# A change to a kernel

A Trainium2 kernel in Tile. Each change is traced through the code before it is run; then its result is given, and at the end why.

## The inputs

From the reference program:

~~~python
D_MODEL = 2048
BATCH = 1
SEQ = 512
DEPTH = 2
N_META = 16
GRID_W = 64
EPS = 1e-5
N_EVEN = (DEPTH + 1) // 2
N_ODD = DEPTH // 2
SSD_HEAD_DIM = 64
SSD_WIDTH = D_MODEL
SSD_HEADS = SSD_WIDTH // SSD_HEAD_DIM
SSD_GROUPS = 8
SSD_STATE = 128
SSD_GN = SSD_GROUPS * SSD_STATE
SSD_CONV = 5
SSD_CONV_CH = SSD_WIDTH + 2 * SSD_GN
CHUNK = 128
CONV_WIDTH = D_MODEL
CONV_KERNEL = 31
IN_E_SIZES = (SSD_WIDTH,
              SSD_WIDTH,
              SSD_GN,
              SSD_GN,
              SSD_HEADS,
              SSD_HEADS,
              CONV_WIDTH,
              CONV_WIDTH,
              CONV_WIDTH)
IN_E = sum(IN_E_SIZES)
OUT_E = SSD_WIDTH + CONV_WIDTH
NA_HEAD_DIM = 64
NA_WIDTH = D_MODEL
NA_HEADS = NA_WIDTH // NA_HEAD_DIM
NA_KH = 8
NA_KW = 16
IN_O = 4 * NA_WIDTH
kernel_name = "hybrid_ssd_conformer_natten_encoder"
_drawn_inputs = setup_inputs
def setup_inputs(seed: int = 0) -> dict:
    key = jax.random.key(seed)
    ks = jax.random.split(key, 24)
    f32 = jnp.float32
    ne, no = N_EVEN, N_ODD
    def nrm(k, shape, scale):
        return jax.random.normal(k, shape, f32) * scale
    dt0 = jnp.exp(jax.random.uniform(ks[6], (ne, 2, SSD_HEADS), f32, math.log(1e-3), math.log(1e-1)))
    return {
        "x": nrm(ks[0], (BATCH, SEQ, D_MODEL), 1.0),
        "meta_tokens": nrm(ks[1], (N_META, D_MODEL), 1.0),
        "e_norm_g": 1.0 + nrm(ks[2], (ne, D_MODEL), 0.02),
        "e_w_in": nrm(ks[3], (ne, D_MODEL, IN_E), D_MODEL ** -0.5),
        "e_conv_w": nrm(ks[4], (ne, SSD_CONV, SSD_CONV_CH), SSD_CONV ** -0.5),
        "e_conv_b": nrm(ks[5], (ne, SSD_CONV_CH), 0.02),
        "e_dt_bias": dt0 + jnp.log(-jnp.expm1(-dt0)),
        "e_A_log": jnp.log(jax.random.uniform(ks[7], (ne, 2, SSD_HEADS), f32, 1.0, 16.0)),
        "e_D": 1.0 + nrm(ks[8], (ne, SSD_HEADS), 0.1),
        "e_ssd_norm_g": 1.0 + nrm(ks[9], (ne, SSD_WIDTH), 0.02),
        "e_dw_w": nrm(ks[10], (ne, CONV_KERNEL, CONV_WIDTH), CONV_KERNEL ** -0.5),
        "e_dw_b": nrm(ks[11], (ne, CONV_WIDTH), 0.02),
        "e_ln_g": 1.0 + nrm(ks[12], (ne, CONV_WIDTH), 0.02),
        "e_ln_b": nrm(ks[13], (ne, CONV_WIDTH), 0.02),
        "e_w_out": nrm(ks[14], (ne, OUT_E, D_MODEL), OUT_E ** -0.5),
        "o_norm_g": 1.0 + nrm(ks[15], (no, D_MODEL), 0.02),
        "o_w_in": nrm(ks[16], (no, D_MODEL, IN_O), D_MODEL ** -0.5),
        "o_rpb": nrm(ks[17], (no, NA_HEADS, 2 * NA_KH - 1, 2 * NA_KW - 1), 0.1),
        "o_w_out": nrm(ks[18], (no, NA_WIDTH, D_MODEL), NA_WIDTH ** -0.5),
        "final_norm_g": 1.0 + nrm(ks[19], (D_MODEL,), 0.02),
    }
def setup_inputs(seed=0):
    import zlib
    import numpy as np
    out = dict(_drawn_inputs(seed))
    spreads = {}
    factors = {'e_norm_g': 3.063,
     'e_conv_b': 2.984,
     'e_ssd_norm_g': 4.989,
     'e_dw_b': 7.484,
     'e_ln_g': 8.0,
     'e_ln_b': 8.0,
     'o_norm_g': 8.0,
     'o_rpb': 8.0,
     'final_norm_g': 24.731,
     'e_D': 27.845}
    for name, (base, spread) in spreads.items():
        noise = np.random.default_rng([zlib.crc32(name.encode()), seed]).standard_normal(out[name].shape)
        drawn = base * np.exp(spread * noise) if base else spread * noise
        out[name] = __import__('jax').numpy.asarray(drawn.astype(out[name].dtype))
    for name, factor in factors.items():
        out[name] = (out[name] * factor).astype(out[name].dtype)
    return out
~~~

## The kernel

This version passes the check below. Parts that the changes do not touch are left out, as marked.

~~~python
from collections import deque
from contextlib import ExitStack
import numpy as np
import concourse.bacc as bacc
import concourse.bass as bass
import concourse.tile as tile
from concourse import mybir
from concourse._compat import with_exitstack
from concourse.bass_utils import run_bass_kernel_spmd
F32 = mybir.dt.float32
F32R = mybir.dt.float32r
AF = mybir.ActivationFunctionType
ALU = mybir.AluOpType
P = 128
D = 2048
KT = D // P
KH = KT // 2
NM = 16
S = 512
L = NM + S
HL = L // 2
GW = 64
# ... lines 23 to 26 left out
HD = 64
CH = 88
NC = L // CH
NH = 32
KC = 31
KW = 16
# ... lines 33 to 35 left out
RUN = 7 * 31 + 32 + 16
SOFF = tuple(16 * w - WIN0[w] + 7 * 31 + 31 for w in range(NWIN))
NK = GR * WC + NM
WIN = ((0, 208, ((0, 0, 8), (80, 8, 16)), 64), (64, NK, ((16, 0, WC),), 0), (208, NK, ((0, 0, WC),), 256), (336, 208, ((0, 8, 16), (144, 24, 8)), 128))
# ... lines 40 to 42 left out
for _n, _w in (("eg", 16), ("cw", 160), ("cb", 32), ("sg", 16), ("dw", 16 * KC), ("db", 16),
               ("lg", 16), ("lb", 16), ("og", 16), ("fg", 16), ("dd", 16), ("dtb", 1), ("al", 1)):
# ... lines 45 to 47 left out
SB_, CB_ = 7000, 6000
ORD = (5, 1, 2, 6, 7, 3, 4)
BANK = {5: "c", 1: "a", 2: "b", 6: "a", 7: "e", 3: "c", 4: "e"}
ORDF = (1, 2, 3, 6, 7, 5, 4)
BANKF = {1: "a", 2: "b", 3: "c", 6: "a", 7: "e", 5: "f", 4: "e"}
ORDT = (1, 2, 6, 7, 4, 5, 3)
BANKT = {1: "a", 2: "b", 6: "a", 7: "e", 4: "f", 5: "c", 3: "d"}
ORDL = (4, 2, 3, 1, 7, 5, 6)
BANKL = {4: "e", 2: "b", 3: "d", 1: "a", 7: "f", 5: "c", 6: "a"}
# ... lines 57 to 62 stand in the diff
NRES = 4
SMB = 5
POB = 1
ZLAG = 1
SBB = 2
CON = {}
_o = 0
for _n, _w in (("id", 128), ("sel", 64), ("mu", CH), ("ml", CH), ("am", NWIN * WC), ("one", 128)):
    CON[_n] = (_o, _o + _w)
# ... lines 72 to 74 left out
def hybrid_encoder(ctx: ExitStack, tc: tile.TileContext, hT, win, wdt, wout, oin, oout, par, con,
# ... lines 76 to 78 left out
    cp = ctx.enter_context(tc.tile_pool(name="cp", bufs=1))
    ring = ctx.enter_context(tc.tile_pool(name="ring", bufs=16))
    wp = ctx.enter_context(tc.tile_pool(name="wp", bufs=3))
    tp = ctx.enter_context(tc.tile_pool(name="tp", bufs=2))
    dr = ctx.enter_context(tc.tile_pool(name="dr", bufs=1, space=bass.MemoryType.DRAM))
    pstack = ctx.enter_context(ExitStack())
    psp = [pstack.enter_context(tc.tile_pool(name="pp", bufs=2, space=bass.MemoryType.PSUM))]
# ... lines 86 to 89 left out
    def pool(**kw):
        return tc.tile_pool(reuse_waits="tile", **kw)
    def pr(n, a=0, b=None):
        lo, hi = PAR[n]
        return prm[:, lo + a:(hi if b is None else lo + b)]
    def cn(n):
        lo, hi = CON[n]
        return cst[:, lo:hi]
    ident = cn("id")
    ones = cn("one")
# ... lines 100 to 105 stand in the diff
    t4_d = dr.tile([KH, P, HL], F32, name="t4_d")
    h1_d = dr.tile([KT, P, L], F32, name="h1_d")
    o_d = dr.tile([KT, P, S], F32, name="o_d")
# ... lines 109 to 124 stand in the diff
    panels += [oout[m] for m in range(2 * NORMF)]
    panels += [(oout[2 * j], oout[2 * j + 1], 3 if j == NORMF else 2 * (j == KT // 2 - 1)) for j in range(NORMF, KT // 2)]
    halves = deque()
    todo = deque()
    pend = deque()
    AHEAD = 3
    wx = [None, None]
    def load(a, hf, pool=None, tag="raw", bufs=3):
        raw = (pool or wp).tile([P, KH, a.shape[2]], F32, name=tag, tag=tag, bufs=bufs)
        nc.sync.dma_start(raw, a[:, hf * KH:(hf + 1) * KH, :])
        return raw
    class Entry:
        def __init__(self, get, issue=None, post=None):
            self.get, self.issue, self.post, self.issued = get, issue, post, False
# ... lines 139 to 142 left out
    def block_ops(pa, pb, last=False):
        s = {}
        def start():
            s["y"] = load(pb, 0, wx[0], "wy", 2)
            nc.gpsimd.dma_start(s["y"], pb[:, KH:, :], accum_op=ALU.add)
# ... lines 148 to 152 left out
        def second():
            s["d"] = load(pb, 1)
            return s["y"]
        def both():
            keep("a", pa, 0)
            return keep("b", pa, 1, wx[0], "wb", 1)
        def two():
            s["z"] = wx[0].tile([P, KH, P], F32, name="wy", tag="wy", bufs=2)
# ... lines 161 to 217 left out
        raw, post = pend.popleft()
        M = raw.shape[2]
        wh = wp.tile([P, KH, M], F32R, name="wh", tag="wh")
# ... lines 221 to 230 left out
    def sproj(bt, evac, n=HL, order=ORD, bank=BANK, hook=None, mid=None):
        while len(halves) < AHEAD and (todo or pend):
            fetch()()
        banks = {}
        for i, b in enumerate(order):
            wh, wl, M = halves.popleft()
            new = bank[b] not in banks
            if new:
                banks[bank[b]] = wx[1].tile([P, 512], F32, name="pb", tag="pb")[:, :n]
            hs, ls, lo = bt[b]
            o = banks[bank[b]]
            for k in range(KH):
                for j, (w, u) in enumerate(((wh, hs[k]), (wh, ls[k]), (wl, hs[k]))):
                    nc.tensor.matmul(o, w[:, k, :], u[:, lo:lo + n], start=(new and k == 0 and j == 0),
                                     stop=(k == KH - 1 and j == 2), skip_group_check=not new)
                if mid and k == KH // 2:
                    mid(b)
            evac(b, o, banks)
            if pend:
                fetch()()
            if hook:
                hook(i)
    def proj(hs, ls, lo=0, N=HL):
        nb = 1 if N > HL else 2
        while len(halves) < AHEAD and (todo or pend):
            fetch()()
        ps = None
        for hf in range(2):
            wh, wl, M = halves.popleft()
            if ps is None:
                ps = psp[0].tile([P, nb, 512], F32, name="ps", tag="ps")
            for k in range(KH):
                kk = hf * KH + k
                for j, (w, u) in enumerate(((wh, hs[kk]), (wh, ls[kk]), (wl, hs[kk]))):
                    for n in range(nb):
                        nc.tensor.matmul(ps[:M, n, :N], w[:, k, :], u[:, lo + n * N:lo + (n + 1) * N],
                                         start=(kk == 0 and j == 0), stop=(kk == KT - 1 and j == 2))
            if pend:
                fetch()()
        return ps[:M, 0, :N] if nb == 1 else ps[:M, :, :N]
    def rtiles():
        hs = [ring.tile([P, L], F32R, name="rh", tag="rh") for _ in range(1)]
        ls = [ring.tile([P, L], F32R, name="rl", tag="rl") for _ in range(1)]
        return hs[0], ls[0]
    def split(src, g=None, n=L):
# ... lines 276 to 283 left out
    def colsum(acc, pool, tag):
        ps = pool.tile([P, 2, 512], F32, name="cs", tag=tag)
        for i in range(2):
            for j, a in enumerate(acc):
                nc.tensor.matmul(ps[:, i, :HL], ones, a[:, i * HL:(i + 1) * HL], start=(j == 0), stop=(j == len(acc) - 1))
        return ps[:, :, :HL]
    def rstd_row(acc, n, cw, pool, tag, dst=None, nb=2, mid=None):
        m = n // cw
        ps = pool.tile([P, nb, 512], F32, name="cs", tag=tag)
        acc = acc if isinstance(acc, list) else [acc]
        for j in range(m):
            for i, a in enumerate(acc):
                nc.tensor.matmul(ps[:cw, 0, j:j + 1], a[:, j * cw:(j + 1) * cw], ones[:, 0:1],
                                 start=(i == 0), stop=(i == len(acc) - 1))
        if mid:
            mid()
        r = tp.tile([P, 8], F32, name="r8", tag="r8", bufs=2)
        nc.vector.tensor_scalar(r[:cw, :m], ps[:cw, 0, :m], 1.0 / D, EPS, op0=ALU.mult, op1=ALU.add)
        nc.scalar.activation(r[:cw, :m], r[:cw, :m], AF.Sqrt)
        nc.vector.reciprocal(r[:cw, :m], r[:cw, :m])
        hn = m // 2
        rows = [pool.tile([P, nb, 512], F32, name="cr", tag=tag) for _ in range(2 // nb)]
        for j in range(m):
            i = j // hn
            nc.tensor.matmul(rows[i // nb][:, i % nb, (j % hn) * cw:(j % hn + 1) * cw], r[:cw, j:j + 1].to_broadcast([cw, P]),
                             ident[:cw, :cw], start=True, stop=True)
        rows = [t[:, :, :hn * cw] for t in rows]
        if dst is not None:
            for i, t in enumerate(rows):
                nc.vector.tensor_copy(h2(dst)[:, i * nb:(i + 1) * nb], t)
        return rows[0]
    rs0 = cp.tile([P, L], F32, name="rs0")
    rsa = cp.tile([P, L], F32, name="rsa")
    spare = [cp.tile([P, L + NM], F32, name=n) for n in ("accl", "accy")]
    accl, accy = (t[:, :L] for t in spare)
    bgs = deque()
    bgc = deque()
    def pump(q, budget):
        while budget > 0 and q:
            try:
# ... lines 324 to 329 stand in the diff
        psb = c0.enter_context(tc.tile_pool(name="psb", bufs=1, space=bass.MemoryType.PSUM))
        sp = c0.enter_context(tc.tile_pool(name="sp", bufs=1))
        dp = c0.enter_context(tc.tile_pool(name="dp", bufs=1))
        us, ls = [], []
        raws = []
        nc.gpsimd.memset(rs0[:, 0:1], 1.0)
        nc.scalar.activation(rs0[:, 0:1], rs0[:, 0:1], AF.Sqrt)
        first_x = sp.tile([P, 2, L], F32, name="hraw", tag="T", bufs=2)
        wd0 = load(wdt, 0)
        nc.sync.dma_start(first_x[:, 0], hT[0])
        wd1 = load(wdt, 1)
        todo.popleft()
        todo.popleft()
        todo.extendleft([Entry(lambda: wd1), Entry(lambda: wd0)])
        fetch()()
        for tag, n, bufs in (("T", 2, 2), ("T", 2, 2), ("cq", 2, 2), ("cq", 2, 2), ("xb", 4, 1), ("pv", 4, 1)):
            t = first_x if not raws else sp.tile([P, n, L], F32, name="hraw", tag=tag, bufs=bufs)
            for i in range(n):
                k = len(raws)
                if k:
                    nc.sync.dma_start(t[:, i], hT[k])
                raws.append(t[:, i])
# ... lines 352 to 355 left out
        for k in range(KT):
            h, l = split(raws[k], pr("eg", k, k + 1))
            us.append(h)
            ls.append(l)
        rs0h = h2(rs0)
        def squares(lo, hi):
            for k in range(lo, hi):
                ac, raw = (accy, accl)[k % 2], raws[k]
                nc.scalar.activation(ac if k < 2 else raw, raw, AF.Square)
# ... lines 365 to 373 left out
        xpi = [0]
        def conv5(ps, ct, tag, bufs):
            x = xp[xpi[0] % 2]
            xpi[0] += 1
            nc.vector.tensor_tensor(h2(x[:, 2:L + 2]), ps, rs0h, op=ALU.mult)
            o = sp.tile([P, L], F32, name="cv", tag=tag, bufs=bufs)
            wv = lambda j: pr("cw", 5 * ct + j, 5 * ct + j + 1)
            nc.scalar.activation(o, x[:, 2:L + 2], AF.Identity, bias=pr("cb", ct, ct + 1), scale=wv(2))
            for j in (0, 1, 3, 4):
# ... lines 383 to 407 stand in the diff
        first_b = []
        def first_glu():
            nc.vector.tensor_tensor(sg0, sg0, rs0, op=ALU.mult)
            nc.scalar.activation(sg0, sg0, AF.Sigmoid)
            nc.vector.tensor_tensor(sg0, sg0, rs0, op=ALU.mult)
            u = gp.tile([P, L + KC - 1], F32, name="up", tag="up", bufs=3)
            pads(u)
            nc.vector.tensor_tensor(h2(u[:, 15:L + 15]), pv0, h2(sg0), op=ALU.mult)
            bgc.append(conv31(0, u))
        sg0 = gp.tile([P, L], F32, name="sg", tag="sig", bufs=1)
        v0 = sp.tile([P, L], F32, name="v0", tag="xs", bufs=4)
        ps = proj(us, ls)
        nc.scalar.activation(h2(v0)[:J], ps, AF.Copy)
        squares(0, 8)
        ps = proj(us, ls)
        nc.scalar.activation(h2(sg0), ps, AF.Copy)
        squares(8, KT)
        pp0 = []
        rstd_row([accl, accy], L, CH, psb, "big", rs0, mid=lambda: pp0.append(proj(us, ls)))
        pv0 = pp0[0]
        pb0 = proj(us, ls)
        t4 = [sp.tile([P, 2, L], F32, name=f"dt{i}", tag=tg, bufs=2) for i, tg in enumerate(("T", "T", "cq", "cq"))]
        v, e, w, z, la, fc, wd, dexp = [t4[i // 2][:J, i % 2] for i in range(8)]
        first_glu()
        first_b.append(conv5(pb0, 16, "bT", 1))
        nc.vector.tensor_tensor(v, v0[:J], rs0[:J], op=ALU.mult)
        nc.vector.tensor_scalar_add(v, v, pr("dtb")[:J])
        nc.scalar.activation(e, v, AF.Abs)
        nc.scalar.activation(e, e, AF.Exp, scale=-1.0)
# ... lines 437 to 451 left out
        tc.keep_in_program_order(nc.scalar.activation(av, pr("al")[:J], AF.Exp))
# ... lines 453 to 455 left out
        nc.gpsimd.memset(rf[:, ::CH], 0.0)
# ... lines 457 to 478 left out
        for nm, src in (("fcol", fc), ("dcol", dt), ("wcol", wd)):
            pt = psb.tile([P, 512], F32, name="pt", tag="sm", bufs=2)
# ... lines 481 to 486 left out
        def ssd(g, bT, cT, xs, zs):
# ... lines 488 to 501 left out
            for c in range(NC):
                pt = psb.tile([P, 512], F32, name="pt", tag="sm", bufs=2)
# ... lines 504 to 513 left out
                st = psb.tile([P, 512], F32, name="st", tag="sm", bufs=2)
# ... lines 515 to 528 left out
            for i in range(2):
                gs, cs = [], []
                for j in range(2):
                    hl = 2 * i + j
                    hd = HPG * g + hl
                    T = sp.tile([CH, 2, L], F32, name="T", tag="T", bufs=2)
# ... lines 535 to 547 left out
                    nc.vector.tensor_tensor(cq[:, 1, :L - CH], cq[:, 1, :L - CH], cT[:, :L - CH], op=ALU.mult)
                    yield 1050
                    for d in range(2):
                        for c in range(NC):
                            sl = slice(c * CH, (c + 1) * CH)
                            nc.scalar.activation(T[:, d, sl], T[:, d, sl], AF.Copy, scale=dcol[:, c, d, hd:hd + 1])
                        nc.vector.tensor_tensor(T[:, d], T[:, d], cbs[d], op=ALU.mult)
                    yield 1900
                    nc.vector.tensor_tensor(T[:, 0], T[:, 0], T[:, 1], op=ALU.add)
                    yield 650
                    gs.append(T)
                    cs.append(cq)
                py = psb.tile([P, 2, 512], F32, name="py", tag="big")
                for c in range(NC):
                    sl = slice(c * CH, (c + 1) * CH)
                    terms = [[], []]
                    for j in range(2):
                        hs = slice((2 * i + j) * HD, (2 * i + j + 1) * HD)
                        terms[j].append((xb[:, c, hs], gs[j][:, 0, sl]))
                        if c > 0:
                            terms[j].append((pv[:, c - 1, 0, hs], cs[j][:, 0, sl]))
                        if c < NC - 1:
                            terms[j].append((pv[:, NC - 2 - c, 1, hs], cs[j][:, 1, sl]))
                    nt = len(terms[0])
                    for q in range(nt):
                        for j in range(2):
                            a, b = terms[j][q]
                            nc.tensor.matmul(py[j * HD:(j + 1) * HD, c // 3, (c % 3) * CH:(c % 3 + 1) * CH], a, b,
                                             start=(q == 0), stop=(q == nt - 1))
                ti = 2 * g + i
                y = xs[i]
                nc.vector.scalar_tensor_tensor(h2(y), h2(y), pr("dd", ti, ti + 1), py[:, :, :HL], op0=ALU.mult, op1=ALU.add)
                nc.vector.tensor_tensor(y, y, zs[i], op=ALU.mult)
                nc.gpsimd.dma_start(yz_d[ti], y)
                if ti == 0:
                    nc.scalar.activation(accy, y, AF.Square)
                else:
                    nc.scalar.activation(zs[i], y, AF.Square)
                    nc.vector.tensor_tensor(accy, accy, zs[i], op=ALU.add)
# ... lines 587 to 593 stand in the diff
            nc.vector.tensor_tensor(h2(sg), ps, rs0h, op=ALU.mult)
            nc.scalar.activation(sg, sg, AF.Sigmoid)
            nc.gpsimd.tensor_tensor(sg, sg, rs0, op=ALU.mult)
            step()
            ps = proj(us, ls)
            u = gp.tile([P, L + KC - 1], F32, name="up", tag="up", bufs=3)
            pads(u)
            nc.vector.tensor_tensor(h2(u[:, 15:L + 15]), ps, h2(sg), op=ALU.mult)
            bgc.append(conv31(i, u))
            step()
        for g in range(NG):
            for i in range(gcut[g], gcut[g + 1]):
                if i:
                    glu_tile(i)
            bT = conv5(proj(us, ls), 16 + g, "bT", 1) if g else first_b[0]
            step()
            cT = conv5(proj(us, ls), 24 + g, "cT", 2)
            step()
            xs, zs = [], []
            for i in range(2):
                xs.append(conv5(proj(us, ls), 2 * g + i, "xs", 4))
                step()
            for i in range(2):
                ps = proj(us, ls)
                zt = sp.tile([P, L], F32, name="zt", tag="zt", bufs=2)
                nc.vector.tensor_tensor(h2(zt), ps, rs0h, op=ALU.mult)
                nc.scalar.activation(zt, zt, AF.Silu)
                zs.append(zt)
                step()
            bgs.append(ssd(g, bT, cT, xs, zs))
        for i in range(gcut[NG], KT):
            glu_tile(i)
# ... lines 626 to 694 stand in the diff
        for t, i in ((vT, 3 * p), (tk, 3 * p + 2)):
            src = vqk_d[i]
            q.dma_start(t[:, 80:464], src[:, 80:464])
            q.dma_start(two(t, 0, 480, 64), two(src, NM, 448, 64))
            q.dma_start(two(t, 64, 400, NM), two(src, 0, 0, NM))
        q.dma_start(tq, vqk_d[3 * p + 1, :, NM:])
        for a, t in enumerate(bts):
            q.dma_start(t, bass.AP(tensor=rpb.tensor, offset=rpb.offset + (2 * p + a) * 465 + 16,
# ... lines 703 to 717 stand in the diff
                yield hs, ls
        def tsplit(h, l, t, neg=False):
            if neg:
                nc.scalar.activation(h, t, AF.Copy, scale=-1.0)
                nc.vector.scalar_tensor_tensor(l, t, -1.0, h.bitcast(F32), op0=ALU.mult, op1=ALU.subtract)
            else:
                nc.scalar.activation(h, t, AF.Copy)
                nc.vector.tensor_tensor(l, t, h.bitcast(F32), op=ALU.subtract)
        def combos(src, g=None):
            ta, tb = [], []
            add = nc.vector.tensor_tensor
            for k in range(KH):
                x, y = stream(src(k)), stream(src(KH + k))
                if g is not None:
                    for t, kk in ((x, k), (y, KH + k)):
                        nc.scalar.activation(t, t, AF.Identity, scale=pr(g, kk, kk + 1))
# ... lines 734 to 742 left out
                ta.append(a)
                tb.append(b)
                yield
            yield ta, tb
        def fourth(hs, ls):
            ts = deque()
            for k in range(0, KH + 4, 2):
                now = [ts.popleft() for _ in range(2 if k >= 4 else 0)]
                for kk in range(k, min(k + 2, KH)):
                    t = slot("sr4")
                    nc.gpsimd.dma_start(t[:, :HL], t4_d[kk])
                    ts.append((hs[kk][:, HL:], ls[kk][:, HL:], t[:, :HL]))
# ... lines 755 to 762 left out
        def merge(x, y):
            u = ev.tile([P, HL], F32, name="u2", tag="u2", bufs=2)
            x1, x2, y1, y2 = x[:, :HL], x[:, HL:], y[:, :HL], y[:, HL:]
            vv, st = nc.vector.tensor_tensor, nc.vector.scalar_tensor_tensor
            def evac(n, p, banks):
                if n == 1:
                    nc.scalar.activation(x1, p, AF.Copy)
                elif n == 2:
                    vv(x1, x1, p, op=ALU.add)
                elif n == 6:
                    nc.scalar.activation(u, p, AF.Copy)
                    vv(y2, u, banks["c"], op=ALU.add)
                elif n == 7:
                    st(y2, y2, -1.0, p, op0=ALU.mult, op1=ALU.subtract)
                elif n == 3:
                    vv(x2, u, p, op=ALU.add)
                elif n == 4:
                    st(y1, u, -1.0, p, op0=ALU.mult, op1=ALU.subtract)
            return evac
        def merge_first(x, y):
            u = ev.tile([P, HL], F32, name="u2", tag="u2", bufs=2)
            x1, x2, y1, y2 = x[:, :HL], x[:, HL:], y[:, :HL], y[:, HL:]
            vv, st = nc.vector.tensor_tensor, nc.vector.scalar_tensor_tensor
            def evac(n, p, banks):
                if n == 1:
                    nc.scalar.activation(x1, p, AF.Copy)
                elif n == 2:
                    vv(x1, x1, p, op=ALU.add)
                elif n == 6:
                    nc.scalar.activation(u, p, AF.Copy)
                    vv(x2, u, banks["c"], op=ALU.add)
                elif n == 7:
                    st(y2, u, -1.0, p, op0=ALU.mult, op1=ALU.subtract)
                elif n == 5:
                    vv(x2, x2, p, op=ALU.add)
                    vv(y2, y2, p, op=ALU.subtract)
                elif n == 4:
                    st(y1, u, -1.0, p, op0=ALU.mult, op1=ALU.subtract)
            return evac
        def merge_last(x, y):
            x1, x2, y1, y2 = x[:, :HL], x[:, HL:], y[:, :HL], y[:, HL:]
            vv, cp = nc.vector.tensor_tensor, nc.scalar.activation
            def evac(n, p, banks):
                if n == 4:
                    cp(y1, p, AF.Copy, scale=-1.0)
                elif n == 2:
                    cp(x1, p, AF.Copy)
                elif n == 3:
                    cp(x2, p, AF.Copy)
                elif n == 1:
                    vv(x1, x1, p, op=ALU.add)
                elif n == 7:
                    cp(y2, p, AF.Copy, scale=-1.0)
                    vv(y1, y1, p, op=ALU.subtract)
                elif n == 5:
                    vv(x2, x2, p, op=ALU.add)
                    vv(y2, y2, p, op=ALU.subtract)
                elif n == 6:
                    vv(x2, x2, p, op=ALU.add)
                    vv(y1, y1, p, op=ALU.subtract)
                    vv(y2, y2, p, op=ALU.subtract)
            return evac
        filling = deque()
        near = {}
        def following(src, g):
            def go(hs, ls):
# ... lines 829 to 836 stand in the diff
                pre(m)
                ps = proj(hs, ls)
# ... lines 839 to 856 stand in the diff
                done(2 * j, x, None)
# ... lines 858 to 873 stand in the diff
                nc.vector.tensor_tensor(t, r, t, op=ALU.add)
            nc.sync.dma_start(pt_d[k], t)
        phase(lambda k: yz_d[k], "sg", done_a, after=following(lambda k: yb_d[k], None), pre=pre_a)
        acc1 = accy
# ... lines 878 to 884 stand in the diff
                res[m] = stream(pt_d[m]), stream(hT[m]) if m < 4 * NORM else None
        def done_b(m, t, ps):
            r0, r1 = res.pop(m)
            if r1 is not None:
# ... lines 889 to 895 stand in the diff
            nc.scalar.activation(r1[:, :NM], r0[:, :NM], AF.Copy)
            nc.scalar.activation(r1[:, NM:].rearrange("p (c r) -> p r c", r=GR), r0[:, NM:].rearrange("p (r c) -> p r c", r=GR), AF.Copy)
            nc.sync.dma_start(h1_d[m], r1)
            if m >= KT - 2:
                near[m] = r1
            if m == 0:
                nc.scalar.activation(acc1, r1, AF.Square)
            else:
                sq = tp.tile([P, L], F32, name="sq1", tag="st", bufs=2)
                nc.scalar.activation(sq, r1, AF.Square)
                nc.vector.tensor_tensor(acc1, acc1, sq, op=ALU.add)
        phase(lambda k: yb_d[k], None, done_b, after=following(lambda k: near.get(k, h1_d[k]), "og"), pre=pre_b)
        rs1, rsq = rs0, rsa
        def done_c(m, t, ps):
            if m == 0:
                rstd_row(acc1, L, CH, wx[1], "pb", rs1, 1)
# ... lines 912 to 918 stand in the diff
            if m == 4 * NORM:
                tq = tp.tile([P, L], F32, name="tq0", tag="st", bufs=2)[:, :S]
                o = PAR["cw"][0]
                ahead[0] = (spare[0], tq, spare[1], [prm[:, o + a * RUN:o + (a + 1) * RUN] for a in range(2)])
                load_pair(0, *ahead[0], nc.gpsimd)
        def restore(hs, ls):
            for k in range(KH):
                t = stream(h1_d[k])
                g = pr("og", k, k + 1)
                nc.scalar.activation(hs[k][:, HL:], t[:, HL:], AF.Identity, scale=g)
                nc.vector.scalar_tensor_tensor(ls[k][:, HL:], t[:, HL:], g, hs[k][:, HL:].bitcast(F32), op0=ALU.mult, op1=ALU.subtract)
                if k in (2, 5):
                    yield
            while True:
                yield
# ... lines 934 to 939 stand in the diff
        psb = c2.enter_context(pool(name="psd", bufs=1, space=bass.MemoryType.PSUM))
        ak = c2.enter_context(pool(name="ak", bufs=1))
        ap = c2.enter_context(pool(name="ap", bufs=1))
        am = cn("am").rearrange("p (w c) -> p w c", w=NWIN)
        bms, bmi = [], [0] * NWIN
        for w, (_, n, _, m) in enumerate(WIN):
            bms.append([ak.tile([P, n], F32, name=f"bm{w}{i}") for i in range(4)])
            for t in bms[w]:
                nc.gpsimd.memset(t[:, m:m + NM], 0.0)
# ... lines 949 to 953 left out
        class Pair:
            def __init__(self, p):
                self.p = p
                if p in ahead:
                    self.tk, self.tq, self.vT, self.bt = ahead[p]
                else:
                    self.vT, self.tk = (ak.tile([P, L + NM], F32, name=n, tag=n, bufs=2) for n in ("vT", "tk"))
                    self.tq = ak.tile([P, S], F32, name="tq", tag="tq", bufs=2)
                    self.bt = [ak.tile([P, RUN], F32, name="bt", tag="bt", bufs=4) for _ in range(2)]
                    load_pair(p, self.tk, self.tq, self.vT, self.bt, nc.sync)
                self.bm, self.sb, self.sm, self.mx, self.pT = {}, {}, {}, {}, {}
            def high(self):
                self.kh, self.kl = (ak.tile([P, L + NM], F32R, name=n, tag=n, bufs=2) for n in ("kh", "kl"))
                self.qh, self.ql = (ak.tile([P, S], F32R, name=n, tag=n, bufs=2) for n in ("qh", "ql"))
                nc.scalar.activation(self.kh, self.tk, AF.Copy)
                nc.scalar.activation(self.qh, self.tq, AF.Copy)
# ... lines 970 to 972 left out
            def values(self):
                self.vt = ak.tile([P, 6, P], F32, name="vt", tag="vt", bufs=2)
                for i0, i1 in ((0, 4), (4, 6)):
                    pt = psb.tile([P, 512], F32, name="ptv", tag="sm", bufs=SMB)
# ... lines 977 to 981 left out
            def bias(self):
# ... lines 983 to 992 left out
            def scores(self, ws):
# ... lines 994 to 999 left out
                for w in ws:
                    st, n = WIN[w][:2]
                    for a in range(2):
                        pqs[a, w] = psb.tile([P, 512], F32, name="pq", tag="sm", bufs=SMB)
                    for j, (x, y) in enumerate(((self.qh, self.kh), (self.ql, self.kh), (self.qh, self.kl))):
                        for a in range(2):
                            hs = slice(a * HD, (a + 1) * HD)
# ... lines 1007 to 1019 left out
            def turn(self, a):
# ... lines 1021 to 1029 left out
                pb = psb.tile([P, 512], F32, name="pb", tag="sm", bufs=SMB)
# ... lines 1031 to 1042 left out
            def mix(self, o, zt=None):
                for w in range(NWIN):
                    nq = len(PLAN[w])
                    for q, it in enumerate(PLAN[w]):
                        for a in range(2):
                            hs = slice(a * HD, (a + 1) * HD)
# ... lines 1049 to 1058 left out
            ps = psp[0].tile([P, 1, 512], F32, name="ps", tag="ps")[:, 0]
# ... lines 1060 to 1183 left out
        hs, ls = hs2, ls2
    with ExitStack() as c3:
# ... lines 1186 to 1188 left out
        wx[1] = c3.enter_context(pool(name="psf", bufs=4, space=bass.MemoryType.PSUM))
        wx[0] = c3.enter_context(pool(name="wf", bufs=1))
        SH = S // 2
# ... lines 1192 to 1219 left out
        def square(m, t, lo=0, hi=S):
            if m in (0, 2 * NORMF):
                nc.scalar.activation((accy if m else accl)[:, :S], t, AF.Square)
            else:
                sq = tp.tile([P, L], F32, name="sq2", tag="st", bufs=2)[:, :S]
# ... lines 1225 to 1231 left out
        def after(m, t):
# ... lines 1233 to 1240 left out
        gen = combos()
        for m in range(2 * NORMF):
            r1 = residual(m)
# ... lines 1244 to 1265 left out
        bt = {1: (hs[:KH], ls[:KH], 0), 2: (hs[KH:], ls[KH:], 0), 3: (hs[KH:], ls[KH:], SH), 4: (hs[:KH], ls[:KH], SH),
              5: (t1, t2, 0), 7: (t1, t2, SH), 6: (t3, t4, 0)}
        gen = fourth()
        sum_, rhs_, sqs = {}, {}, [[], []]
        def sums(h):
            sum_[h] = psr.tile([P, 512], F32, name="cs", tag="r", bufs=2)
# ... lines 1272 to 1285 left out
        order = list(reversed(range(KT)))
        def row(h):
            ps = psp[0].tile([P, 1, 512], F32, name="ps", tag="ps")[:, 0, :SH]
# ... lines 1289 to 1292 left out
        def scale(h, rw, ms, qs=(nc.sync, nc.sync)):
# ... lines 1294 to 1384 left out
def _constants():
# ... lines 1386 to 1395 left out
    for w in range(NWIN):
        c = 16 * w + np.arange(P) // GR
        cs = np.clip(c - KW // 2, 0, GW - KW)
# ... lines 1399 to 1404 left out
def layout(inp):
    f = {k: np.asarray(v) for k, v in inp.items()}
    c = np.ascontiguousarray
    hT = c(np.concatenate([f["meta_tokens"], f["x"][0]], axis=0).T).reshape(KT, P, L)
# ... lines 1409 to 1411 left out
    win = pan(np.concatenate([w[:, :6144], w[:, 6208:]], axis=1), 96)
    wdt = pan(w[:, 6144:6208], 1)[0]
    wo = f["e_w_out"][0]
    wout = np.stack([pan(wo[:D], KT), pan(wo[D:], KT)])
# ... lines 1416 to 1419 left out
    def taps(a):
        k, n = a.shape
        return a.reshape(k, n // P, P).transpose(2, 1, 0).reshape(P, -1)
    par = np.zeros((P, NPAR), np.float32)
    for n, a in (("eg", chan(f["e_norm_g"][0])), ("cw", taps(f["e_conv_w"][0])), ("cb", chan(f["e_conv_b"][0])),
                 ("sg", chan(f["e_ssd_norm_g"][0])), ("dw", taps(f["e_dw_w"][0])), ("db", chan(f["e_dw_b"][0])),
                 ("lg", chan(f["e_ln_g"][0])), ("lb", chan(f["e_ln_b"][0])), ("og", chan(f["o_norm_g"][0])),
                 ("fg", chan(f["final_norm_g"])), ("dd", chan(np.repeat(f["e_D"][0], HD))),
                 ("dtb", f["e_dt_bias"][0].reshape(64, 1)), ("al", f["e_A_log"][0].reshape(64, 1))):
# ... lines 1429 to 1445 left out
~~~

## The check

Each version is built for the chip and then run in the instruction-level simulator with its race detector on. The run must end, and the outputs must be finite and agree with the reference within bounds. A version can fail by a data race, a semaphore race, a deadlock, NaN or inf, wrong values, a read of memory that it has not written, or a refusal by the build. The simulator fills memory that was never written with NaN and refuses most reads of bytes that still belong to an earlier tile. Tile gives a tile its slot at its first write; tiles of one tag take their slots in the order in which the code first writes them, while other ready work may be reordered; a deadlock over slots is found when the kernel is built.

## Change 1, to the kernel above

~~~diff
--- before.py
+++ after.py
@@ -57,6 +57,9 @@
 NORM = 2
 NORMF = 2
 EARLY = 4
+NPROD = (9, 4)
+LATEC = 12
+SIDE = 1300
 SRB, SRC = 5, 3
 NPRE = 14
 LATE = (5, 5, 4)
@@ -100,6 +103,7 @@
     def h2(ap):
         return ap.rearrange("p (a b) -> p a b", a=2)
     yz_d = dr.tile([KT, P, L], F32, name="yz_d")
+    zb_d = dr.tile([KT, P, L], F32, name="zb_d")
     cv_d = dr.tile([KT, P, L], F32, name="cv_d")
     pt_d = dr.tile([KT, P, L], F32, name="pt_d")
     yb_d = dr.tile([KT, P, L], F32, name="yb_d")
@@ -109,16 +113,15 @@
     vqk_d = dr.tile([3 * KT, P, L], F32, name="vqk_d")
     panels = [wdt]
     glu = lambda i: [win[80 + i], win[64 + i]]
-    gcut = [0, 1, 2, 3, 4, 6, 7, 8, 10]
+    gcut = [0, 2, 4, 5, 7, 8, 10, 11, 13]
     for g in range(NG):
         for i in range(gcut[g], gcut[g + 1]):
             panels += glu(i)
         panels += [win[32 + g], win[40 + g], win[16 + 2 * g], win[17 + 2 * g], win[2 * g], win[2 * g + 1]]
     for i in range(gcut[NG], KT):
         panels += glu(i)
-    panels += [win[48 + m] for m in range(KT)]
     vqk = [oin[b + p] for p in range(KT) for b in (32, 0, 16)]
-    for seq in ([wout[0, (m + 2 * NORM) % KT] for m in range(KT)], [wout[1, m] for m in range(KT)], vqk):
+    for seq in ([win[48 + m] for m in range(KT)], [wout[0, (m + 2 * NORM) % KT] for m in range(KT)], [wout[1, m] for m in range(KT)], vqk):
         panels += seq[:2 * NORM]
         panels += [(seq[2 * j], seq[2 * j + 1], 3 if j == NORM else int(2 * j + 2 == len(seq))) for j in range(NORM, len(seq) // 2)]
     panels += [oin[48 + p] for p in range(KT)]
@@ -324,6 +327,13 @@
                 budget -= next(q[0])
             except StopIteration:
                 q.popleft()
+    def side(budget, n=2):
+        if bgc:
+            for _ in range(n):
+                bgc[0].more()
+            pump(bgc, budget)
+        else:
+            pump(bgs, budget)
     gstack = ctx.enter_context(ExitStack())
     gp = gstack.enter_context(tc.tile_pool(name="gp", bufs=1))
     with ExitStack() as c0:
@@ -383,25 +393,45 @@
                 nc.vector.scalar_tensor_tensor(o, x[:, j:j + L], wv(j), o, op0=ALU.mult, op1=ALU.add)
             nc.scalar.activation(o, o, AF.Silu)
             return o
-        def conv31(i, u):
-            wv = lambda j: pr("dw", KC * i + j, KC * i + j + 1)
-            a0 = gp.tile([P, L], F32, name="a0", tag="a0", bufs=1)
-            a1 = gp.tile([P, L], F32, name="a1", tag="a1", bufs=1)
-            nc.scalar.activation(a0, u[:, 15:15 + L], AF.Identity, bias=pr("db", i, i + 1), scale=wv(15))
-            nc.scalar.activation(a1, u[:, 14:14 + L], AF.Identity, scale=wv(14))
-            rest = [j for j in range(KC) if j not in (14, 15)]
-            for q, j in enumerate(rest):
-                a = (a0, a1)[q % 2]
-                nc.vector.scalar_tensor_tensor(a, u[:, j:j + L], wv(j), a, op0=ALU.mult, op1=ALU.add)
+        class conv31:
+            def __init__(self, i, u):
+                self.i, self.u = i, u
+                self.main, self.prods = self.taps(), None
+            def wv(self, j):
+                return pr("dw", KC * self.i + j, KC * self.i + j + 1)
+            def __next__(self):
+                return next(self.main)
+            def taps(self):
+                i, u, wv = self.i, self.u, self.wv
+                a0 = gp.tile([P, L], F32, name="a0", tag="a0", bufs=1)
+                a1 = gp.tile([P, L], F32, name="a1", tag="a1", bufs=1)
+                nc.scalar.activation(a0, u[:, 15:15 + L], AF.Identity, bias=pr("db", i, i + 1), scale=wv(15))
+                nc.scalar.activation(a1, u[:, 14:14 + L], AF.Identity, scale=wv(14))
+                rest = [j for j in range(KC) if j not in (14, 15)]
+                n = NPROD[i >= LATEC]
+                self.prods = self.products(a1, rest[:n])
+                for j in rest[n:]:
+                    nc.vector.scalar_tensor_tensor(a0, u[:, j:j + L], wv(j), a0, op0=ALU.mult, op1=ALU.add)
+                    yield 620
+                while self.prods:
+                    yield 1e9
+                nc.vector.tensor_tensor(a0, a0, a1, op=ALU.add)
+                nc.gpsimd.dma_start(cv_d[i], a0)
                 yield 620
-            nc.vector.tensor_tensor(a0, a0, a1, op=ALU.add)
-            nc.gpsimd.dma_start(cv_d[i], a0)
-            yield 620
-            if i == 0:
-                nc.scalar.activation(accl, a0, AF.Copy)
-            else:
-                nc.vector.tensor_tensor(accl, accl, a0, op=ALU.add)
-            yield 620
+                if i == 0:
+                    nc.scalar.activation(accl, a0, AF.Copy)
+                else:
+                    nc.vector.tensor_tensor(accl, accl, a0, op=ALU.add)
+                yield 620
+            def products(self, a1, js):
+                for j in js:
+                    p = tp.tile([P, L], F32, name="pt", tag="st", bufs=2)
+                    nc.scalar.activation(p, self.u[:, j:j + L], AF.Identity, scale=self.wv(j))
+                    nc.gpsimd.dma_start(a1, p, accum_op=ALU.add)
+                    yield
+            def more(self):
+                if self.prods and next(self.prods, self) is self:
+                    self.prods = None
         def pads(u):
             nc.gpsimd.memset(u[:, 0:15], 0.0)
             nc.gpsimd.memset(u[:, L + 15:L + 30], 0.0)
@@ -587,7 +617,7 @@
                 yield 2100
         def step():
             pump(bgs, SB_)
-            pump(bgc, CB_)
+            side(CB_)
         def glu_tile(i):
             ps = proj(us, ls)
             sg = gp.tile([P, L], F32, name="sg", tag="sig", bufs=1)
@@ -626,69 +656,18 @@
         pump(bgs, 1e9)
     sstack = ctx.enter_context(ExitStack())
     sr = [sstack.enter_context(pool(name="sr", bufs=SRB, side="right"))]
-    srn = [0]
+    srn, more = [0], [False]
     def slot(name="srt"):
-        i = srn[0] % (SRB + SRC) if len(sr) > 1 else 0
+        i = srn[0] % (SRB + SRC if more[0] else SRB)
         srn[0] += 1
-        return sr[i >= SRB].tile([P, L], F32, name=name, tag="srt")
+        if i < SRB:
+            return sr[0].tile([P, L], F32, name=name, tag="srt")
+        return gp.tile([P, L], F32, name=name, tag=("a0", "a1", "sig")[i - SRB], bufs=1)
     def stream(src, q=nc.gpsimd):
         t = slot()
         if src is not None:
             q.dma_start(t, src)
         return t
-    ready = {}
-    with ExitStack() as c1:
-        psb = c1.enter_context(pool(name="psc", bufs=1, space=bass.MemoryType.PSUM))
-        zb = c1.enter_context(pool(name="zbp", bufs=14))
-        big = c1.enter_context(pool(name="big", bufs=16))
-        rp = c1.enter_context(pool(name="rp", bufs=1))
-        mu = accl
-        zbs = []
-        xc = []
-        acq = rp.tile([P, L], F32, name="acq")
-        def ln():
-            nc.vector.tensor_scalar_mul(h2(mu), colsum([accl], psb, "cs"), 1.0 / D)
-            yield 600
-            for i in range(KT):
-                t = big.tile([P, L], F32, name="xc", tag="xc")
-                nc.gpsimd.dma_start(t, cv_d[i])
-                nc.vector.tensor_tensor(t, t, mu, op=ALU.subtract)
-                xc.append(t)
-                sq = tp.tile([P, L], F32, name="sq", tag="st", bufs=2)
-                if i == 0:
-                    nc.scalar.activation(acq, t, AF.Square)
-                else:
-                    nc.scalar.activation(sq, t, AF.Square)
-                    nc.vector.tensor_tensor(acq, acq, sq, op=ALU.add)
-                yield 1250
-            rsl = mu
-            rstd_row(acq, L, CH, psb, "cs", rsl)
-            yield 1500
-            for i in range(KT):
-                while len(zbs) <= i:
-                    yield 1000
-                nc.vector.scalar_tensor_tensor(xc[i], xc[i], pr("lg", i, i + 1), rsl, op0=ALU.mult, op1=ALU.mult)
-                nc.scalar.activation(xc[i], xc[i], AF.Silu, bias=pr("lb", i, i + 1))
-                nc.vector.tensor_tensor(xc[i], xc[i], zbs[i], op=ALU.mult)
-                nc.gpsimd.dma_start(yb_d[i], xc[i])
-                yield 1250
-        for m in range(KT):
-            ps = proj(us, ls)
-            t = zb.tile([P, L], F32, name="zb", tag="zb")
-            nc.vector.tensor_tensor(h2(t), ps, rs0h, op=ALU.mult)
-            nc.scalar.activation(t, t, AF.Silu)
-            zbs.append(t)
-            if bgc:
-                pump(bgc, 7000)
-                if not bgc:
-                    bgs.append(ln())
-            else:
-                pump(bgs, 7000)
-            if m == KT - 3:
-                for k in range(SRB):
-                    ready[k] = stream(yz_d[k], nc.sync)
-        pump(bgs, 1e9)
-    gstack.close()
     def load_pair(p, tk, tq, vT, bts, q):
         def two(ap, o, step, n):
             return bass.AP(tensor=ap.tensor, offset=ap.offset + o, ap=[list(ap.ap[0]), [step, 2], [1, n]])
@@ -703,15 +682,16 @@
                                    ap=[[1, KW], [31, GR], [1, RUN]]))
     ahead = {}
     with ExitStack() as c1:
-        sr.append(c1.enter_context(pool(name="sr2", bufs=SRC)))
         wx[1] = c1.enter_context(pool(name="pse", bufs=4, space=bass.MemoryType.PSUM))
         tr = c1.enter_context(pool(name="tr", bufs=KH))
         wx[0] = c1.enter_context(pool(name="wx", bufs=1))
         ev = c1.enter_context(pool(name="ev", bufs=1))
+        def xy(n):
+            return gp.tile([P, L + KC - 1], F32, name=n, tag="up", bufs=3)[:, :L]
         def fill(src, g, q=nc.gpsimd):
             hs, ls = [], []
             for k in range(KT):
-                t = src(k) if k in near else ready.pop(k) if k in ready else stream(src(k), q)
+                t = src(k) if k in near else stream(src(k), q)
                 h, l = split(t, None if g is None else pr(g, k, k + 1))
                 hs.append(h)
                 ls.append(l)
@@ -829,8 +809,8 @@
                 filling.append(fill(src, g))
                 return filling[0]
             return go
-        def phase(src, g, done, n2=KT // 2, after=None, pre=lambda m: None):
-            for hs, ls in filling.popleft() if filling else fill(src, g, nc.sync):
+        def phase(src, g, done, n2=KT // 2, after=None, pre=lambda m: None, given=None, drain=True):
+            for hs, ls in given or filling.popleft():
                 pass
             gen = combos(src, g)
             for m in range(2 * NORM):
@@ -839,18 +819,25 @@
                 done(m, None, ps)
                 for _ in range(KH // (2 * NORM)):
                     next(gen)
+                side(9000)
             ta, tb = next(gen)
             bt = blocks(hs, ls, ta, tb)
             gen = fourth(hs, ls)
             for j in range(NORM, n2):
-                x, y = (ev.tile([P, L], F32, name=n, tag="xy", bufs=3) for n in ("cx", "cy"))
+                x, y = (xy(n) for n in ("cx", "cy"))
                 pre(2 * j)
                 pre(2 * j + 1)
-                if j == NORM:
-                    sproj(bt, merge_first(x, y), order=ORDF, bank=BANKF, hook=lambda i: next(gen, None))
-                elif j < n2 - 1:
-                    sproj(bt, merge(x, y), hook=lambda i: next(gen, None))
+                if j < n2 - 1:
+                    def hook(i):
+                        next(gen, None)
+                        side(SIDE, 1)
+                    if j == NORM:
+                        sproj(bt, merge_first(x, y), order=ORDF, bank=BANKF, hook=hook)
+                    else:
+                        sproj(bt, merge(x, y), hook=hook)
                 else:
+                    if drain:
+                        side(1e9)
                     tail = after(hs, ls)
                     sproj(bt, merge_last(x, y), order=ORDL, bank=BANKL,
                           hook=lambda i: [next(tail) for _ in range(LATE[i - 3])] if 3 <= i < 6 else None)
@@ -858,16 +845,55 @@
                 done(2 * j + 1, y, None)
             return hs, ls
         res = {}
+        mu, rsl, nzb = accl, rsa, [0]
+        def ln():
+            ps = colsum([accl], psp[0], "ps")
+            nc.vector.tensor_scalar_mul(h2(mu), ps, 1.0 / D)
+            yield 600
+            for i in range(KT):
+                t = stream(cv_d[i])
+                nc.vector.tensor_tensor(t, t, mu, op=ALU.subtract)
+                nc.gpsimd.dma_start(cv_d[i], t)
+                if i == 0:
+                    nc.scalar.activation(rsl, t, AF.Square)
+                else:
+                    sq = tp.tile([P, L], F32, name="sq", tag="st", bufs=2)
+                    nc.scalar.activation(sq, t, AF.Square)
+                    nc.vector.tensor_tensor(rsl, rsl, sq, op=ALU.add)
+                yield 1300
+            rstd_row(rsl, L, CH, psp[0], "ps", rsl)
+            yield 1500
+            for i in range(KT):
+                while nzb[0] <= i:
+                    yield 1e9
+                t, z = stream(cv_d[i]), stream(zb_d[i])
+                nc.vector.scalar_tensor_tensor(t, t, pr("lg", i, i + 1), rsl, op0=ALU.mult, op1=ALU.mult)
+                nc.scalar.activation(t, t, AF.Silu, bias=pr("lb", i, i + 1))
+                nc.vector.tensor_tensor(t, t, z, op=ALU.mult)
+                nc.gpsimd.dma_start(yb_d[i], t)
+                yield 1300
+        def done_z(m, t, ps):
+            if t is None:
+                t = xy("cx")
+                nc.vector.tensor_tensor(h2(t), ps, rs0h, op=ALU.mult)
+            else:
+                nc.vector.tensor_tensor(t, t, rs0, op=ALU.mult)
+            nc.scalar.activation(t, t, AF.Silu)
+            nc.sync.dma_start(zb_d[m], t)
+            nzb[0] = m + 1
+        bgs.append(ln())
+        phase(lambda k: hT[k], "eg", done_z, after=following(lambda k: yz_d[k], "sg"), given=[(us, ls)], drain=False)
+        more[0] = True
         def pre_a(m):
             if m >= 2 * NORM:
                 res[m] = stream(hT[(m + 2 * NORM) % KT])
         def done_a(m, t, ps):
             if m == 0:
-                rstd_row(accy, L, CH, wx[1], "pb", rsa, 1)
+                rstd_row(accy, L, CH, wx[1], "pb", rs0, 1)
             if t is None:
-                t = ev.tile([P, L], F32, name="cx", tag="xy", bufs=3)
+                t = xy("cx")
                 nc.scalar.activation(h2(t), ps, AF.Copy)
-            nc.vector.tensor_tensor(t, t, rsa, op=ALU.mult)
+            nc.vector.tensor_tensor(t, t, rs0, op=ALU.mult)
             k = (m + 2 * NORM) % KT
             if m >= 2 * NORM:
                 r = res.pop(m)
@@ -878,7 +904,7 @@
         def pre_b(m):
             if m < 2 * NORM:
                 for k in ([0, 1] if m == 0 else [m + 1] if m + 1 < 2 * NORM else []):
-                    r = ev.tile([P, L], F32, name="cx", tag="xy", bufs=3)
+                    r = xy("cx")
                     nc.sync.dma_start(r, pt_d[k])
                     res[k] = r, None
             else:
@@ -889,7 +915,7 @@
                 nc.vector.tensor_tensor(r0, r0, r1, op=ALU.add)
             if t is None:
                 nc.vector.tensor_tensor(h2(r0), h2(r0), ps, op=ALU.add)
-                r1 = ev.tile([P, L], F32, name="cx", tag="xy", bufs=3)
+                r1 = xy("cx")
             else:
                 nc.vector.tensor_tensor(r0, r0, t, op=ALU.add)
                 r1 = t
@@ -912,7 +938,7 @@
                 nc.vector.tensor_scalar_mul(rsq, rs1, -0.125)
             row = rsq if m % 3 == 1 else rs1
             if t is None:
-                t = ev.tile([P, L], F32, name="cx", tag="xy", bufs=3)
+                t = xy("cx")
                 nc.scalar.activation(h2(t), ps, AF.Copy)
             nc.vector.tensor_tensor(t, t, row, op=ALU.mult)
             nc.sync.dma_start(vqk_d[m], t)
@@ -934,6 +960,7 @@
         us, ls = phase(lambda k: h1_d[k], "og", done_c, len(vqk) // 2, after=restore)
     wx[0] = None
     sstack.close()
+    gstack.close()
     pstack.close()
     psp[0] = pstack.enter_context(pool(name="pz", bufs=2, space=bass.MemoryType.PSUM))
     with ExitStack() as c2:
~~~

### Trace

1. The hunks in order.
 - Constants `NPROD`, `LATEC`, `SIDE`.
 - `zb_d` in DRAM; the `win[48+m]` panels move to the paired sequence; `gcut` is denser.
 - `side()` runs `more()` and then pumps one queue.
 - `conv31` becomes a class; part of its taps go through `tp` tag "st" and accumulating DMAs into `a1`.
 - `step()` calls `side`.
 - `slot()`: indices 5 to 7 of 8 now use `gp` tags "a0", "a1", "sig", one buffer each; pool `sr2`, `ready` and block psc are removed, and `gstack` stays open.
 - `xy()` takes `gp` tag "up", 3 buffers, in place of `ev` tag "xy".
 - `phase` gets `given`, `drain` and side calls.
 - The new `ln`, `done_z` and a z phase; phase A's row moves from `rsa` to `rs0`.
 - `gstack.close()` comes after `sstack.close()`.

2. Accumulating DMAs. `nc.gpsimd.dma_start(a1, p, accum_op=ALU.add)` repeats on the same bytes of `a1`. The Trainium skill's DMA page says that an accumulate loses another write landing between its read and its write, unless the earlier semaphore is awaited. Each one writes tile `a1`, so Tile orders it after the previous writer with a wait. The final `tensor_tensor(a0, a0, a1)` is traced only after `prods` is None. F32 SBUF to F32 SBUF on the Pool queue is the legal place for an accumulate. Closed.

3. Can the "up" tag block the convolutions? An early convolution has 20 direct taps and 9 products, needing a tenth `next` to become None: about 5 side calls. A late one has 25 taps and 4 products. There are 48 + 30 = 78 `step()` calls. Convolution 0 ends at call 6, 1 at 11, 2 at 16, 3 at 21; convolution 3 arrives before call 12 and 4 before call 20. In the middle, 9 arrives before 48 and 6 ended at 38. At the end, 15 arrives before 78 and 12 ended at 72. Three buffers suffice. After call 78, 14 has 18 taps and 2 products, and 15 has not started. In the z phase `side(9000)` after m=0 gives 14 its last reads of `u`; after m=1, 15 has 13 taps; after m=3 its 25 taps and 4 products are traced. `xy("cx")` needs only one free slot meanwhile, and one is free.

4. Does `ln` finish before `yb_d` is read? Convolution 15 ends at the first hook of j=2. Hooks 1 to 6 of j=2 run cv tiles 0 to 5, j=3 runs 6 to 12, j=4 runs 13 to 15, the rstd row and outputs 0 to 2, j=5 outputs 3 to 9 (`nzb` is 10), j=6 outputs 10 and 11 and then the 1e9 wait. In phase A, `side(9000)` after m=0 runs 12 to 15. So `yb_d` is complete before phase A's tail, and `zb_d[i]` is written before its read by the `nzb` test. `ln` took 16 + 32 = 48 slot indices.

5. PSUM: `ln` takes "ps" tiles of two banks from `psp[0]` (2 buffers, 4 banks) beside pse's 4 banks, 8 in all. It runs where no `proj` result is pending. `rs0` is overwritten at phase A m=0, after the last `done_z`; `rsa` serves `ln` only, until `done_c`. Closed.

6. The replaced slots. Formerly indices 5, 6, 7 drew any free buffer of a 3-buffer pool; now each index owns exactly one. Does some tile stay live while the index returns to it, with its release depending on the newcomer? Counting `srn` up to `pre_b(4)`: z combos 16, z fourth 8, `ln` 48, fill for A 16, combos A 16, `res` in A 12 (m = 4..15), fourth A 8, fill for B 16 (`near` still empty), combos B 16. The sum is 156, which is 4 modulo 8. Hidden `slot` calls in the 8-trip loops of combos or fourth, if any, would add multiples of 8 when made once per trip.

7. At j=2 of phase B: `res[m] = stream(pt_d[m]), stream(hT[m])` for m=4 takes indices 4, 5 and for m=5 takes 6, 7. So `pt_d[5]` sits in tag "a1" and hT[4], hT[5] in "a0" and "sig". `done_b` first does `r0 += r1`, which depends only on the two loads, so the hT tiles in "a0" and "sig" are freed early. `r0` of m=5 is freed only after `nc.vector.tensor_tensor(r0, r0, t, op=ALU.add)` and the copies after it, where t is `y`, the finished output of this `sproj`.

8. The hooks run `fourth`: `t = slot("sr4")` for kk = 0..7 takes indices 0,1,2,3,4,5,6,7. kk=0..3 go to `sr` (5 buffers, one held by `pt_d[4]`), kk=4 reuses kk=0's once it is consumed, kk=5 takes "a0", free. kk=6 takes index 6, tag "a1", one buffer, held by `pt_d[5]`. Its `dma_start(t[:, :HL], t4_d[kk])` must wait for `done_b(5)`.

9. Does `done_b(5)` depend on kk=6? `fourth` handles `hs[kk][:, HL:]`, `ls[kk][:, HL:]` with the t4 tile; its body and `blocks` are left out. The printed lines fix their role: `restore` rewrites exactly `hs[k][:, HL:]` for k < KH after them, the last section pairs block 4 with `hs[:KH]` at the second half, and `ORDF` puts block 4 last, after the six steps of `fourth`. So block 4 multiplies `hs[6][:, HL:]` made from the kk=6 tile. In `merge_first`, n == 4 writes `y1`, and `done_b(5)` reads `y`. The chain is: kk=6 load, `hs[6]`, block 4, `y1`, `done_b(5)`, release of `pt_d[5]`, kk=6 load. It is closed.

10. Why this did not bite before: the old indices have the same residue (16+16+12+8+16+16 = 84, also 4). But `sr2` had three buffers and only `pt_d[5]` held one: kk=5 and kk=6 took the other two, and kk=7 waited for kk=5. Reordering does not help now, since every link is a data dependence except the last, the wait for the one buffer of "a1", and tiles of one tag take their slots in the order in which the code first writes them.

11. Phase A for comparison: `pre_a(4)` comes at 16+8+48+16+16 = 104, residue 0; its two held tiles lie in `sr`, and the single-buffer tags are free. Phase A goes through.

12. Weighing: the accumulating DMAs, the "up" tag, `ln` and PSUM close. The "a1" cycle in phase B is independent of schedule and would be met when slots are assigned, at the build. The remaining doubt is the left-out body of `fourth` and `blocks`. The forecast is a slot deadlock.

Verdict before the run: it deadlocks (chance of passing: 10 in 100).

### Result

The version deadlocked.

~~~text
DeadlockException: Deadlock detected!
Tile sr4_18339 (needed by I-18340, InstDMACopy from kernel.py::733) is waiting for a slot of tag 'a1' of pool 'gp' (bufs=1); all of that tag's slots are held by srt_18198.
Tile srt_19571 (needed by I-19572, InstDMACopy from kernel.py::669) is waiting for a slot of tag 'a0' of pool 'gp' (bufs=1); all of that tag's slots are held by srt_18722.
Tile srt_19583 (needed by I-19584, InstDMACopy from kernel.py::669) is waiting for a slot of tag 'sig' of pool 'gp' (bufs=1); all of that tag's slots are held by srt_18962.
Tile wy_18941 (needed by I-18942, InstDMACopy from kernel.py::137) is waiting for a slot of tag 'wy' (without tag= or offset=, a tile's tag is its name) of pool 'wx' (bufs=2); all of that tag's slots are held by wy_18453, wy_18699.
Tile wb_18907 (needed by I-18908, InstDMACopy from kernel.py::137) is waiting for a slot of tag 'wb' (without tag= or offset=, a tile's tag is its name) of pool 'wx' (bufs=1); all of that tag's slots are held by wb_18665.
Tile srt_19441 (needed by I-19442, InstDMACopy from kernel.py::669) is waiting for a slot of tag 'srt' (without tag= or offset=, a tile's tag is its name) of pool 'sr' (bufs=5); all of that tag's slots are held by srt_18478, srt_18720, srt_19200, srt_19202, srt_19439.
Tile raw_19115 (needed by I-19116, InstDMACopy from kernel.py::137) is waiting for a slot of tag 'raw' (without tag= or offset=, a tile's tag is its name) of pool 'wp' (bufs=3); all of that tag's slots are held by raw_18697, raw_18875, raw_18939.
Tile wh_18750 (needed by I-18752, InstActivation from kernel.py::225) is waiting for a slot of tag 'wh' (without tag= or offset=, a tile's tag is its name) of pool 'wp' (bufs=3); all of that tag's slots are held by wh_18335, wh_18599, wh_18692.
Tile cx_18718 (needed by I-18780, InstActivation from kernel.py::749) is waiting for a slot of tag 'up' of pool 'gp' (bufs=3); all of that tag's slots are held by cx_18472, cy_18193, cy_18473.
[cut]
~~~

## Trying a fix

Steps 7 to 9 found it: sr4_18339 is the kk=6 tile of `fourth`, and srt_18198, holding 'a1' (bufs=1), is `pt_d[5]`. The repair makes the three buffers interchangeable again, as in `sr2`: one shared `gp` tag for "a0", "a1", "sig". The message is cut.

~~~diff
--- before.py
+++ after.py
@@ -404,6 +404,6 @@
             def taps(self):
                 i, u, wv = self.i, self.u, self.wv
-                a0 = gp.tile([P, L], F32, name="a0", tag="a0", bufs=1)
-                a1 = gp.tile([P, L], F32, name="a1", tag="a1", bufs=1)
+                a0 = gp.tile([P, L], F32, name="a0", tag="tri", bufs=3)
+                a1 = gp.tile([P, L], F32, name="a1", tag="tri", bufs=3)
                 nc.scalar.activation(a0, u[:, 15:15 + L], AF.Identity, bias=pr("db", i, i + 1), scale=wv(15))
                 nc.scalar.activation(a1, u[:, 14:14 + L], AF.Identity, scale=wv(14))
@@ -445,5 +445,5 @@
             nc.vector.tensor_tensor(h2(u[:, 15:L + 15]), pv0, h2(sg0), op=ALU.mult)
             bgc.append(conv31(0, u))
-        sg0 = gp.tile([P, L], F32, name="sg", tag="sig", bufs=1)
+        sg0 = gp.tile([P, L], F32, name="sg", tag="tri", bufs=3)
         v0 = sp.tile([P, L], F32, name="v0", tag="xs", bufs=4)
         ps = proj(us, ls)
@@ -621,5 +621,5 @@
         def glu_tile(i):
             ps = proj(us, ls)
-            sg = gp.tile([P, L], F32, name="sg", tag="sig", bufs=1)
+            sg = gp.tile([P, L], F32, name="sg", tag="tri", bufs=3)
             nc.vector.tensor_tensor(h2(sg), ps, rs0h, op=ALU.mult)
             nc.scalar.activation(sg, sg, AF.Sigmoid)
@@ -663,5 +663,5 @@
         if i < SRB:
             return sr[0].tile([P, L], F32, name=name, tag="srt")
-        return gp.tile([P, L], F32, name=name, tag=("a0", "a1", "sig")[i - SRB], bufs=1)
+        return gp.tile([P, L], F32, name=name, tag="tri", bufs=3)
     def stream(src, q=nc.gpsimd):
         t = slot()
~~~

With `pt_d[5]` in one of three buffers, kk=5 and kk=6 take the others and kk=7 waits for kk=5, the old order at the old residue 4. Space is unchanged: three [P, L] F32 buffers. In code order the early part needs at most `a0`, `a1` and one `sg`, since a convolution ends before the next starts. A later fault hidden by the cut message or the left-out lines is the remaining risk. Chance of passing: 82 in 100.

The patched version gave wrong values.

~~~text
output 0 (1, 512, 2048): relative error 9.485e-01 (under 2e-2 is asked for); farthest at (0, 152, 77): -80.41984558105469 for 43.0844612121582
~~~

### A second try, on top of the first

The first try's cause held: the build ends and a fault that the deadlock hid shows, relative error 9.485e-01. `proj` takes panels in list order. The prologue calls it for `v0`, `sg0`, `pv0`, then `pb0`, which `conv5(pb0, 16, "bT", 1)` uses as group 0's B, so `win[32]` must follow `glu(0)`. With `gcut[1]` moved from 1 to 2, `glu(1)` stands between them: `pb0` gets `win[81]`, `glu_tile(1)` takes `win[65]` as its gate and `win[32]` as its value; `win[40]` onwards fit again. So group 0's B and convolution 1 are wrong. The repair lists `win[32]` right after `glu(0)` and omits it for g=0 later. Restoring `gcut[1]` to 1 would also do, but would undo part of the denser schedule. The z, A, B and vqk sequences match their phases.

~~~diff
--- before.py
+++ after.py
@@ -117,6 +117,6 @@
     for g in range(NG):
         for i in range(gcut[g], gcut[g + 1]):
-            panels += glu(i)
-        panels += [win[32 + g], win[40 + g], win[16 + 2 * g], win[17 + 2 * g], win[2 * g], win[2 * g + 1]]
+            panels += glu(i) + [win[32]] * (i == 0)
+        panels += [win[32 + g]] * (g > 0) + [win[40 + g], win[16 + 2 * g], win[17 + 2 * g], win[2 * g], win[2 * g + 1]]
     for i in range(gcut[NG], KT):
         panels += glu(i)
~~~

The list now begins `wdt`, `win[80]`, `win[64]`, `win[32]`, `win[81]`, `win[65]`, `win[40]`, which is the order of the `proj` calls. The panel count, the tiles and the pump calls stay as they were, so the schedule that just built should build again. The risk is a second fault in values behind this one, in the z phase or `ln`; their printed lines agree with the removed block. Chance of passing: 90 in 100.

The patched version passed the check.

The pass confirms both repairs together: the shared tag ends the deadlock and the reordered panels right the values. It was not run on a chip, and the panel edit was not tested without the shared tag. That `panels` is fetched in list order rests on left-out lines, those that fill `todo` and most of `fetch`; the pass agrees with it. Both faults are cured and the denser `gcut` stays. `a0`, `a1` and `sg` now take buffers in one tag's first-write order, giving up their separate slots. Setting `gcut[1]` back to 1 would also restore the panel order.

## Why change 1 failed

A tile takes a buffer only of its own tag, as the message shows, so a live tile in a one-buffer tag blocks the next user. If the live tile's release depends on that user, no order of work helps. Before the change, `sr2` gave indices 5 to 7 three interchangeable buffers, and the held tile took only one of them.

The second fault is one of order between a list and the calls that consume it. Each `proj` takes the next panel whatever its caller means by it, so the order of `panels` has to be the order of the calls. The panels taken out of order here all come from `win` and have one shape, so the swap neither stopped the build nor raced; only the comparison with the reference showed it. A chip that ran the first try's build would compute the same wrong products. Before the change, `gcut` began 0, 1, so only `glu(0)` stood between `wdt` and `win[32]`, as the calls for `pv0` and `pb0` require.

On a chip. The build stops while the instructions are being ordered, so no program exists and nothing reaches a chip.

The trace in hindsight. The forecast of a deadlock was right, and steps 6 to 9 decided it. Step 9 rested on left-out lines of `fourth` and `blocks`, inferred from `restore` and `ORDF`; the deadlock supports that inference.

The trace noted in step 1 that `gcut` is denser, and step 3 counted the convolutions' arrivals from it, but no step compared `panels` with the `proj` calls of the prologue. That fault lay behind the deadlock and showed only when the first try built and ran.

The failing build never ran, so it settled nothing on values. The patched version keeps the accumulating DMAs into `a1`, the z phase and `ln`, and its pass supports what the trace said of them.

To carry over. When tiles that shared one tag of several buffers are spread over tags with fewer buffers each, find the tag that each long-lived tile falls in and check whether its release depends on a later tile that needs that same buffer. When a table such as `gcut` shapes a list that calls consume in order, match the list against every call, those before the loop included.
